# A change to a kernel

A Trainium2 kernel in Tile. Each change is traced through the code before it is run; then its result is given, and at the end why.

## The inputs

From the reference program:

~~~python
D_MODEL = 1024
BATCH = 1
SEQ = 256
DEPTH = 2
CONV_CH = D_MODEL // 4
CONV_WIDTH = 31
MOBA_HEADS = 4
MOBA_HEAD_DIM = D_MODEL // 16
MOBA_WIDTH = MOBA_HEADS * MOBA_HEAD_DIM
MOBA_BLOCK = 256
MOBA_TOPK = 3
MOBA_Q_CHUNK = 64
GLA_HEADS = 4
GLA_WIDTH = D_MODEL // 2
GLA_DV = GLA_WIDTH // GLA_HEADS
GLA_DK = GLA_DV // 2
GLA_GATE_RANK = 16
GLA_TAU = 16.0
GLA_CHUNK = 32
MIX_WIDTH = CONV_CH + MOBA_WIDTH + GLA_WIDTH
D_FF = 2816
FFN_CONV_WIDTH = 3
NORM_EPS = 1e-6
NEG_INF = -1e30
COL_A = 2 * CONV_CH
COL_B = 3 * MOBA_WIDTH
COL_C_Q = GLA_HEADS * GLA_DK
COL_C_K = GLA_HEADS * GLA_DK
COL_C_V = GLA_WIDTH
COL_C_G = GLA_GATE_RANK
COL_C_R = GLA_WIDTH
COL_C = COL_C_Q + COL_C_K + COL_C_V + COL_C_G + COL_C_R
IN_COLS = COL_A + COL_B + COL_C
CTX_LEN = 256
GRID_W = 64
HEAD_DIM = 64
N_HEADS = D_MODEL // HEAD_DIM
NA_HEADS = N_HEADS // 2
WA_HEADS = N_HEADS - NA_HEADS
WA_KV_HEADS = max(1, WA_HEADS // 4)
NA_KH = 8
NA_KW = 16
WA_WINDOW = 128
WA_BLOCK = 128
N_MOD = 9
def setup_inputs(seed=0):
    out = dict(first_inputs(seed))
    for name, value in second_inputs(seed + 1).items():
        if name != "x":
            out[name + "_2"] = value
    return out
def setup_inputs(seed=0):
    import zlib
    import numpy as np
    out = dict(_drawn_inputs(seed))
    spreads = {}
    factors = {'conv_b': 2.856,
     'conv_ln_b': 5.712,
     'ffn_conv_b': 2.914,
     'b_ada_2': 2.778,
     'norm_g_2': 8.0,
     'qk_norm_g_2': 8.0,
     'na_rpb_2': 8.0,
     'wa_sink_2': 8.0}
    for name, (base, spread) in spreads.items():
        noise = np.random.default_rng([zlib.crc32(name.encode()), seed]).standard_normal(out[name].shape)
        drawn = base * np.exp(spread * noise) if base else spread * noise
        out[name] = __import__('jax').numpy.asarray(drawn.astype(out[name].dtype))
    for name, factor in factors.items():
        out[name] = (out[name] * factor).astype(out[name].dtype)
    return out
~~~

## The kernel

This version passes the check below. Parts that the changes do not touch are left out, as marked.

~~~python
import math
from contextlib import ExitStack
import numpy as np
import concourse.bass as bass
import concourse.tile as tile
from concourse import mybir
from concourse._compat import with_exitstack
F32 = mybir.dt.float32
F32R = mybir.dt.float32r
BF16 = mybir.dt.bfloat16
I32 = mybir.dt.int32
AF = mybir.ActivationFunctionType
OP = mybir.AluOpType
AX = mybir.AxisListType
PSUM = bass.MemoryType.PSUM
DEPTH = 2
D = 1024
KT = 8
T1 = 256
T2 = 512
DFF = 2816
NFT = DFF // 128
MASKED = -(2.0 ** 100)
EPS = 1e-6
LN_EPS = 1e-5
def _offsets(sizes):
    cols, off = {}, 0
    for n, k in sizes:
        cols[n] = (off, k)
        off += k
    return cols, off
# ... lines 32 to 35 left out
NG1 = PV1["cw0"][0]
PV2, NPV2 = _offsets([(f"{n}{l}", k) for l in range(DEPTH) for n, k in (("ng", 24), ("qkg", 4))] +
                     [(f"{n}{l}", k) for l in range(DEPTH) for n, k in (("bada", 72), ("sink", 8))] + [("cc", 16)])
NG2 = PV2["bada0"][0]
CA, NCA = _offsets([("o256", 128), ("o128", 128), ("bt", 128), ("suf", 128), ("cmask", 4)])
C32, NC32 = _offsets([("o1024", 128), ("ident", 128), ("blk64", 128), ("perm", 128), ("cos", 256), ("sin", 256)])
CB, NCB = _offsets([("ident", 128), ("causal", 128), ("wa0", 256), ("wa1", 256)])
class Stream:
    def __init__(self, nc, raw, split, items, rb, hb):
        self.nc, self.raw, self.split, self.items = nc, raw, split, items
        self.rb, self.hb = rb, hb
        self.di = self.si = self.gi = self.ndone = 0
        self.raws, self.parts, self.lows = {}, {}, []
    def late(self):
        while self.lows:
            lo, r, h, n = self.lows.pop(0)
            self.nc.vector.tensor_tensor(lo[:, :n], r[:, :n], h[:, :n], op=OP.subtract)
    def fetch(self):
        while self.di < len(self.items) and self.di < self.si + self.rb - len(self.lows):
            src, n = self.items[self.di]
            r = self.raw.tile([128, 1024], F32, name="wraw", tag="wraw", bufs=self.rb)
            self.nc.sync.dma_start(r[:, :n], src)
            self.raws[self.di] = r
            self.di += 1
    def pump(self):
        nc = self.nc
        self.late()
        room = self.si + 2
        while True:
            self.fetch()
            if self.si in self.raws and self.si < min(room, self.ndone + self.hb):
                n = self.items[self.si][1]
                r = self.raws.pop(self.si)
                h = self.split.tile([128, 1024], F32R, name="wh", tag="wh", bufs=self.hb)
                lo = self.split.tile([128, 1024], F32R, name="wl", tag="wl", bufs=self.hb)
                nc.scalar.activation(h[:, :n], r[:, :n], AF.Copy)
                self.lows.append((lo, r, h, n))
                self.parts[self.si] = (h, lo, n)
                self.si += 1
                if len(self.lows) == self.rb:
                    self.late()
                continue
            break
    def get(self, width):
        while self.gi >= self.si:
            self.pump()
        if self.gi >= self.si - len(self.lows):
            self.late()
        h, lo, n = self.parts.pop(self.gi)
        self.gi += 1
        return (h[:, :n].rearrange("p (k f) -> p k f", f=width), lo[:, :n].rearrange("p (k f) -> p k f", f=width))
    def done(self, n=1):
        self.ndone += n
        self.pump()
@with_exitstack
def body(ctx: ExitStack, tc: tile.TileContext, A, out, stop=None):
    nc = tc.nc
    V, S, PE, G = nc.vector, nc.scalar, nc.tensor, nc.gpsimd
    ctx.enter_context(tc.manual_schedule())
    cp = ctx.enter_context(tc.tile_pool(name="cp", bufs=1))
    wk = ctx.enter_context(tc.tile_pool(name="wk", bufs=2))
    raw = ctx.enter_context(tc.tile_pool(name="raw", bufs=1))
    spl = ctx.enter_context(tc.tile_pool(name="spl", bufs=1))
    pools = {}
    def mm_bank():
        return pools["ps"].tile([128, 512], F32, name="mm", tag="mm", bufs=4)
    def ax_bank():
        return pools["ps"].tile([128, 512], F32, name="ax", tag="ax", bufs=pools["nax"])
    items = []
    def whole(ap, n=1024):
        for i in range(ap.shape[0]):
            items.append((ap[i], n))
    def down_items(ap, cuts):
        for d in range(8):
            k0 = 0
            for n in cuts:
                items.append((ap[d, :, k0 * 128:(k0 + n) * 128], n * 128))
                k0 += n
    for l in range(DEPTH):
        whole(A["w1in"][l])
# ... lines 116 to 118 left out
    for l in range(DEPTH):
        for j in range(2):
            if j == 1:
                whole(A["w2k"][l])
                for half in range(2):
                    k0 = 0
                    for n in (3, 3, 2):
                        items.append((A["w2v"][l, half, :, k0 * 320:(k0 + n) * 320], n * 320))
                        k0 += n
                whole(A["w2q"][l])
                whole(A["w2out"][l])
            for half in range(2):
                whole(A["w2up"][l, j, half])
                down_items(A["w2dn"][l, j, half], (6, 5))
    RB, HB = 3, 6
    ADA_M, ADA_F, TAPS = 2, 1, 3
    st = Stream(nc, raw, spl, items, rb=RB, hb=HB)
    S.preload_act_table_set("natural_log_exp_and_others")
    xres = cp.tile([128, KT, T2], F32, name="xres")
    for k in range(0, KT, 2):
        nc.sync.dma_start(xres[:, k:k + 2, T1:], A["xT"][:, k:k + 2, :])
    c32 = cp.tile([128, NC32], F32, name="c32")
    pv2 = cp.tile([128, NPV2], F32, name="pv2")
    cb = cp.tile([128, NCB], BF16, name="cbf")
    epst = cp.tile([128, 2], F32, name="epst")
    V.memset(epst[:, 0:1], EPS)
    V.memset(epst[:, 1:2], LN_EPS)
    def P(name, i=0, n=1):
        if name in PV2:
            return pv2[:, PV2[name][0] + i:PV2[name][0] + i + n]
        return pv1[:, PV1[name][0] + i:PV1[name][0] + i + n]
    def K(name):
        t, (o, k) = (c32, C32[name]) if name in C32 else (ca, CA[name])
        return t[:, o:o + k]
    def KB(name):
        o, k = CB[name]
        return cb[:, o:o + k]
    cs = cp.tile([128, KT, 2], F32, name="cs")
    arow = cp.tile([72, 2, 128], F32, name="arow")
    mods = [cp.tile([128, 2, 72], F32, name=f"mods{l}") for l in range(DEPTH)]
    gains = [cp.tile([128, 2, 3, 8], F32, name=f"gains{l}") for l in range(DEPTH)]
    gates = [cp.tile([128, 2, 3, 8], F32, name=f"gates{l}") for l in range(DEPTH)]
    NAG = 18
    class Ada:
        def __init__(self):
            self.u = 0
            self.loaded = 0
            self.n = DEPTH * NAG * KT
            self.tiles = {}
            self.bank = None
        def load(self):
            while self.loaded < self.n and self.loaded < self.u + 3:
                l, r = divmod(self.loaded, NAG * KT)
                g, k = divmod(r, KT)
                t = p1.tile([128, 512], F32, name="araw", tag="araw", bufs=3)
                nc.sync.dma_start(t, A["w2ada"][l, g, k])
                self.tiles[self.loaded] = t
                self.loaded += 1
        def fill(self, n):
            for _ in range(n):
                if self.u >= self.n:
                    return
                l, r = divmod(self.u, NAG * KT)
                g, k = divmod(r, KT)
                t = self.tiles.pop(self.u)
                if self.bank is None:
                    self.bank = pools["ps"].tile([128, 128], F32, name="adab", tag="adab", bufs=1)
                    V.memset(self.bank, 0.0)
                for j in range(4):
                    PE.matmul(self.bank[32 * j:32 * j + 2, :], cs[:, k, :], t[:, 128 * j:128 * j + 128],
                              start=(k == 0), stop=(k == KT - 1))
                if k == KT - 1:
                    row = wk.tile([128, 128], F32, name="adarow", tag="adarow", bufs=2)
                    S.activation(row, self.bank, AF.Copy)
                    for c in range(2):
                        G.dma_start(arow[4 * g:4 * g + 4, c, :], row[c:c + 97:32, :])
                    if g == NAG - 1:
                        self.finish(l)
                self.u += 1
                self.load()
        def finish(self, l):
            pt = ax_bank()
            for c in range(2):
                PE.transpose(pt[:, 72 * c:72 * c + 72], arow[:, c, :], K("ident")[:72, :72])
            m = mods[l]
            for c in range(2):
                V.tensor_tensor(m[:, c, :], pt[:, 72 * c:72 * c + 72], P(f"bada{l}", 0, 72), op=OP.add)
                for j in range(3):
                    V.scalar_tensor_tensor(gains[l][:, c, j, :], m[:, c, (3 * j + 1) * 8:(3 * j + 2) * 8], 1.0,
                                           P(f"ng{l}", 8 * j, 8), op0=OP.add, op1=OP.mult)
                    V.tensor_scalar(gates[l][:, c, j, :], m[:, c, (3 * j + 2) * 8:(3 * j + 3) * 8],
                                    0.5 if j != 1 else 1.0, None, op0=OP.mult)
        def upto(self, l):
            self.fill((l + 1) * NAG * KT - self.u)
    ada = Ada()
    tables = ["natural_log_exp_and_others"]
    def lnexp():
        if tables[0] is None:
            tables[0] = "natural_log_exp_and_others"
            S.preload_act_table_set(tables[0])
    def other():
        tables[0] = None
    def mm3(o, wh, wl, xh, xl, start, stop):
        PE.matmul(o, wh, xh, start=start, stop=False)
        PE.matmul(o, wh, xl, start=False, stop=False)
        PE.matmul(o, wl, xh, start=False, stop=stop)
    def rs_act(v, t, eps=0):
        w = pools["wk"].tile([128, pools["w"]], F32, name="w", tag="rw", bufs=2)
        lnexp()
        S.activation(w[:, :t], v, AF.Ln, bias=epst[:, eps:eps + 1])
        r = pools["wk"].tile([128, pools["w"]], F32, name="r", tag="r0", bufs=2)
        S.activation(r[:, :t], w[:, :t], AF.Exp, scale=-0.5)
        S.activation(w[:, :t], r[:, :t], AF.Square)
        return w, r
    def rs_dve(v, t, w, r, eps=0):
        V.scalar_tensor_tensor(w[:, :t], v, EPS if eps == 0 else LN_EPS, w[:, :t], op0=OP.add, op1=OP.mult)
        V.scalar_tensor_tensor(r[:, :t], w[:, :t], -3.0, r[:, :t], op0=OP.add, op1=OP.mult)
        return r
    def rs(v, t, eps=0):
        return rs_dve(v, t, *rs_act(v, t, eps), eps)
    def sumsq(acc, src, first):
        if first:
            S.activation(acc, src, AF.Square)
        else:
            q = sq_tile()
            S.activation(q[:, :256], src, AF.Square)
            V.tensor_tensor(acc, acc, q[:, :256], op=OP.add)
    def mean_rs(acc):
        v = ax_bank()
        PE.matmul(v[:, :256], K("o1024"), acc, start=True, stop=True)
        return rs(v[:, :256], 256)
    def sq_tile():
        return pools["wk"].tile([128, pools["w"]], F32, name="sq", tag="sq", bufs=3)
    def split2(h, lo, src):
        S.activation(h, src, AF.Copy)
        V.tensor_tensor(lo, src, h, op=OP.subtract)
    def new_acc(i=0):
        return wk.tile([128, 256], F32, name="acc", tag=f"acc{i}", bufs=1)
    def gemm_f(n, xh, xl, lo, hi):
        banks = []
        for i in range(0, n, 2):
            ch = [st.get(128) for _ in range(min(2, n - i))]
            bk = [mm_bank() for _ in ch]
            for k in range(KT):
                for b, (wh, wl) in zip(bk, ch):
                    mm3(b[:, :hi - lo], wh[:, k, :], wl[:, k, :], xh[:, k, lo:hi], xl[:, k, lo:hi],
                        k == 0, k == KT - 1)
            banks += bk
        return banks
    with ExitStack() as c1:
        p1 = c1.enter_context(tc.tile_pool(name="p1", bufs=1))
        pools["ps"] = c1.enter_context(tc.tile_pool(name="ps1", bufs=1, space=PSUM))
# ... lines 271 to 273 left out
        pv1 = p1.tile([128, NPV1], F32, name="pv1")
        ca = p1.tile([128, NCA], F32, name="ca")
        gmask = p1.tile([128, 128], I32, name="gmask")
# ... lines 277 to 292 left out
        def normed(gname, first=False):
            r = mean_rs(acc)
            xh = p1.tile([128, KT, T1], F32R, name="xh", tag="xh")
            xl = p1.tile([128, KT, T1], F32R, name="xl", tag="xl")
            ys = {}
            for k in range(KT + 1):
                if k < KT:
                    ys[k] = p1.tile([128, T1], F32, name="y", tag="y", bufs=3)
# ... lines 301 to 308 left out
        def add_res(d, bank):
            nonlocal acc
            V.tensor_tensor(xin[:, d, :], bank[:, :T1], xin[:, d, :], op=OP.add)
            if d == 0:
                acc = new_acc()
                S.activation(acc, xin[:, d, :], AF.Square)
                return
            q = sq_tile()
            S.activation(q[:, :T1], xin[:, d, :], AF.Square)
            behind.append(q)
            while len(behind) > (1 if d < 7 else 0):
                V.tensor_tensor(acc, acc, behind.pop(0)[:, :T1], op=OP.add)
        def mixer(mp, l):
            xh, xl = normed(f"gmix{l}", l == 0)
            gw = mp.tile([17, 256], F32, name="gw")
            nc.sync.dma_start(gw, A["gate"][l])
            pg = mp.tile([32, T1], F32, name="pg")
            G.memset(pg, 1.0)
            at = mp.tile([128, 4, 2, 128], F32, name="at")
            G.memset(at, 0.0)
            hc = mp.tile([128, 2, 30 + T1], F32, name="hc")
            G.memset(hc[:, :, 0:30], 0.0)
            S.preload_act_table_set("sigmoid_and_others")
            def glu(ct):
                bv, bg = gemm_f(2, xh, xl, 0, T1)
                sg = p1.tile([128, T1], F32, name="sg", tag="y", bufs=3)
                other()
                S.activation(sg, bg[:, :T1], AF.Sigmoid)
                V.tensor_tensor(hc[:, ct, 30:30 + T1], bv[:, :T1], sg, op=OP.mult)
                st.done(2)
# ... lines 339 to 348 left out
            acv = mp.tile([128, 2, T1], F32, name="acv")
            taps = [(j, ct) for j in range(31) for ct in range(2)]
            def conv(n):
                for _ in range(min(n, len(taps))):
                    j, ct = taps.pop(0)
                    w = P(f"cw{l}", 31 * ct + j)
                    if j == 0:
                        V.tensor_scalar(acv[:, ct, :], hc[:, ct, 0:T1], w, P(f"cb{l}", ct), op0=OP.mult, op1=OP.add)
                    else:
                        V.scalar_tensor_tensor(acv[:, ct, :], hc[:, ct, j:j + T1], w, acv[:, ct, :],
                                               op0=OP.mult, op1=OP.add)
            def ftile(ev, n=TAPS):
                bank = gemm_f(1, xh, xl, 0, T1)[0]
                ev(bank)
                st.done()
                ada.fill(ADA_M)
                conv(n)
            def vtiles(n, parts, width, dst, hooks):
                banks = [mm_bank() for _ in range(2)]
                k = 0
# ... lines 369 to 385 left out
            def pair(tag):
                return mp.tile([128, 512], F32, name=tag, tag=tag)
            def two(t):
                return t.rearrange("p (a b) -> p a b", a=2)
# ... lines 390 to 427 left out
            def within(par):
                a_ps[par] = ax_bank()
                r0, r1 = 64 * par, 64 * par + 64
                for dt in range(2):
                    for tt in range(2):
                        o = dt * 256 + tt * 128
                        PE.matmul(a_ps[par][:, o:o + 128], two(kg)[r0:r1, dt, tt * 128:tt * 128 + 128],
                                  two(qg)[r0:r1, dt, tt * 128:tt * 128 + 128], start=True, stop=True)
            def masked(par):
                m = bass.AP(tensor=gmask.tensor, offset=gmask.offset, ap=[list(gmask.ap[0]), [0, 2], [1, 128]])
                for dt in range(2):
                    V.copy_predicated(at[:, 2 * dt + par], m,
                                      a_ps[par][:, dt * 256:dt * 256 + 256].rearrange("p (t i) -> p t i", t=2))
            kdm = {}
            def parts(tt):
                kdm[tt] = mp.tile([128, 4, 256], F32, name="kdm", tag="kdm")
                for cc in range(4 if tt == 0 else 3):
                    S.activation(kdm[tt][:, cc, :], two(kd)[:, tt, :], AF.Copy, scale=K("cmask")[:, cc:cc + 1])
            pst, mnm = {}, {}
            def m_scores(h):
                j, r0, r1 = h // 2, 64 * (h % 2), 64 * (h % 2) + 64
                q, k = two(mq), two(mk)
                s_ps = ax_bank()
                PE.matmul(s_ps[:, 0:128], q[r0:r1, j, 0:128], k[r0:r1, j, 0:128], start=True, stop=False)
                PE.matmul(s_ps[:, 0:128], KB("ident"), KB("causal"), start=False, stop=True)
                PE.matmul(s_ps[:, 128:384], q[r0:r1, j, 128:256], k[r0:r1, j, :], start=True, stop=False,
                          skip_group_check=True)
                PE.matmul(s_ps[:, 256:384], KB("ident"), KB("causal"), start=False, stop=True, skip_group_check=True)
                pst[h] = s_ps
            MQ = ((0, 128), (128, 384))
            def m_soft(h):
                s_ps = pst[h]
                nm = wk.tile([128, 2], F32, name="nm", tag="nm", bufs=4)
                sm = wk.tile([128, 2], F32, name="sm", tag="sm", bufs=4)
                p = mp.tile([128, 384], F32, name="p", tag="mp", bufs=2)
                for q, (a, b) in enumerate(MQ):
                    V.tensor_reduce(nm[:, q:q + 1], s_ps[:, a:b], axis=AX.X, op=OP.max, negate=True)
                lnexp()
                for q, (a, b) in enumerate(MQ):
                    S.activation(p[:, a:b], s_ps[:, a:b], AF.Exp, bias=nm[:, q:q + 1], accum_out=sm[:, q:q + 1])
                pst[h] = (p, sm)
            def m_scale(h):
                p, sm = pst[h]
                V.reciprocal(sm, sm)
                for q, (a, b) in enumerate(MQ):
                    V.tensor_scalar(p[:, a:b], p[:, a:b], sm[:, q:q + 1], None, op0=OP.mult)
            def m_trans(h):
                p, _ = pst[h]
                t_ps = ax_bank()
                for i in range(3):
                    PE.transpose(t_ps[:, i * 128:i * 128 + 128], p[:, i * 128:i * 128 + 128], K("ident"))
                pst[h] = mp.tile([128, 384], F32, name="pt", tag="mpt", bufs=2)
                S.activation(pst[h], t_ps[:, 0:384], AF.Copy)
            mo = {}
            def m_av(j):
# ... lines 483 to 491 left out
                om = p1.tile([128, T1], F32, name="om", tag="u", bufs=4)
# ... lines 493 to 496 left out
            yh = mp.tile([128, KT, T1], F32R, name="yh")
            yl = mp.tile([128, KT, T1], F32R, name="yl")
            def m_mean(j):
                om, q = mo[j]
                v = ax_bank()
                PE.matmul(v[:, :T1], K("blk64"), q[:, :T1], start=True, stop=True)
                mo[j] = (om, v, rs_act(v[:, :T1], T1))
            def m_norm(j):
                om, v, (w, r) = mo[j]
                r = rs_dve(v[:, :T1], T1, w, r)
                y = p1.tile([128, T1], F32, name="y", tag="y", bufs=3)
                V.scalar_tensor_tensor(y, om, P(f"mobag{l}", j), r[:, :T1], op0=OP.mult, op1=OP.mult)
                split2(yh[:, 2 + j, :], yl[:, 2 + j, :], y)
# ... lines 510 to 514 left out
            vs = mp.tile([128, 2, 512], F32, name="vs")
            sta = mp.tile([128, 2, 8, 128], F32, name="sta")
            dps = {}
            def states(tt):
                for dt in range(2):
                    dps[dt] = ax_bank()
                    for cc in range(4 if tt == 0 else 3):
                        for par in range(2):
                            h = 2 * dt + par
                            PE.matmul(dps[dt][64 * par:64 * par + 64, cc * 128:cc * 128 + 128],
                                      kdm[tt][:, cc, h * 64:h * 64 + 64], vs[:, tt, h * 128:h * 128 + 128],
                                      start=True, stop=True, skip_group_check=True)
            def scan(tt):
                for cc in range(4 if tt == 0 else 3):
                    c = 4 * tt + cc
                    for dt in range(2):
                        d = dps[dt][:, cc * 128:cc * 128 + 128]
                        if c == 0:
                            V.tensor_copy(sta[:, dt, 1, :], d)
                        else:
                            V.scalar_tensor_tensor(sta[:, dt, c + 1, :], sta[:, dt, c, :],
                                                   two(eg)[:, dt, 32 * c + 31:32 * c + 32], d, op0=OP.mult, op1=OP.add)
# ... lines 537 to 564 left out
            def g_sq(par):
                s4 = wk.tile([128, 4], F32, name="s4", tag="s4", bufs=2)
# ... lines 567 to 571 left out
                w4 = wk.tile([128, 4], F32, name="w4", tag="w4", bufs=2)
                r4 = wk.tile([128, 4], F32, name="r4", tag="r4", bufs=2)
# ... lines 574 to 584 left out
            def g_trans(par):
                gps[par] = ax_bank()
                for i in range(4):
                    PE.transpose(gps[par][:, i * 128:i * 128 + 128], on[par][:, i * 128:i * 128 + 128], K("ident"))
            sr = mp.tile([128, 4, T1], F32, name="sr")
            def g_out(par):
                for dt in range(2):
                    h = 2 * dt + par
                    y = p1.tile([128, T1], F32, name="y", tag="y", bufs=3)
                    V.scalar_tensor_tensor(y, gps[par][:, dt * 256:dt * 256 + 256], P(f"glag{l}", h), sr[:, h, :],
                                           op0=OP.mult, op1=OP.mult)
                    split2(yh[:, 4 + h, :], yl[:, 4 + h, :], y)
            def rtile(j):
                ftile(lambda b: S.activation(sr[:, j, :], b[:, :T1], AF.Copy))
# ... lines 599 to 635 left out
            for ct in range(2):
                y = p1.tile([128, T1], F32, name="y", tag="y", bufs=3)
# ... lines 638 to 657 left out
        for l in range(DEPTH):
            with tc.tile_pool(name=f"mp{l}", bufs=1) as mp:
# ... lines 660 to 663 left out
            with ExitStack() as cf:
                fp = cf.enter_context(tc.tile_pool(name=f"fp{l}", bufs=1))
                xh, xl = normed(f"gffn{l}")
                hids = []
                def conv3(bank, t):
                    u = p1.tile([128, T1], F32, name="u", tag="u", bufs=4)
                    w = lambda j: P(f"fcw{l}", 3 * t + j)
                    S.activation(u, bank[:, :T1], AF.Identity, bias=P(f"fcb{l}", t), scale=w(2))
                    V.scalar_tensor_tensor(u[:, 1:], bank[:, 0:T1 - 1], w(1), u[:, 1:], op0=OP.mult, op1=OP.add)
                    V.scalar_tensor_tensor(u[:, 2:], bank[:, 0:T1 - 2], w(0), u[:, 2:], op0=OP.mult, op1=OP.add)
                    return u
                def pair_out(f, bg, bu):
                    ug = conv3(bg, 2 * f)
                    uu = conv3(bu, 2 * f + 1)
                    other()
                    S.activation(ug, ug, AF.Silu)
                    V.tensor_tensor(uu, ug, uu, op=OP.mult)
                    hh = fp.tile([128, T1], F32R, name="hh", tag=f"hh{f}")
                    hl = fp.tile([128, T1], F32R, name="hl", tag=f"hl{f}")
                    split2(hh, hl, uu)
                    hids.append((hh, hl))
                for f in range(2):
                    pair_out(f, *gemm_f(2, xh, xl, 0, T1))
                    st.done(2)
                for f in range(2, NFT):
                    b0 = gemm_f(1, xh, xl, 0, T1)[0]
                    st.done()
                    ada.fill(ADA_F)
                    b1 = gemm_f(1, xh, xl, 0, T1)[0]
                    pair_out(f, b0, b1)
                    st.done()
                    ada.fill(ADA_F)
                for d in range(8):
                    b = mm_bank()
                    k = 0
                    for _ in range(3):
# ... lines 700 to 703 left out
                        st.done()
                        ada.fill(ADA_F)
                    add_res(d, b)
            if stop == f"ffn{l}":
                nc.sync.dma_start(out, xin)
                return
        r = mean_rs(acc)
        ada.upto(DEPTH - 1)
        for k in range(KT):
            V.scalar_tensor_tensor(xres[:, k, T1:], xin[:, k, :], P("gfin", k), r[:, :T1], op0=OP.mult, op1=OP.mult)
        if stop == "block1":
            nc.sync.dma_start(out, xres[:, :, T1:])
            return
    p2 = ctx.enter_context(tc.tile_pool(name="p2", bufs=1))
    pools["ps"] = ctx.enter_context(tc.tile_pool(name="ps2", bufs=1, space=PSUM))
    pools["nax"] = 4
    pools["wk"], pools["w"] = p2, 512
    HALF = ((1, 0, T1), (0, T1, T2))
    accs = [None, None]
    waiting = []
    xh = p2.tile([128, KT, T2], F32R, name="xh2")
    xl = p2.tile([128, KT, T2], F32R, name="xl2")
    def sq_res(h, d):
        _, a, b = HALF[h]
        if d == 0:
            accs[h] = new_acc(h)
            S.activation(accs[h], xres[:, d, a:b], AF.Square)
            return
        q = sq_tile()[:, :256]
        S.activation(q, xres[:, d, a:b], AF.Square)
        waiting.append((h, q))
        while len(waiting) > (0 if d == 7 else 2):
            i, q = waiting.pop(0)
            V.tensor_tensor(accs[i], accs[i], q, op=OP.add)
    def add_res2(h, d, bank, l, j, lo):
        c, a, b = HALF[h]
        V.scalar_tensor_tensor(xres[:, d, a:b], bank[:, a - lo:b - lo], gates[l][:, c, j, d:d + 1], xres[:, d, a:b],
                               op0=OP.mult, op1=OP.add)
    def norm_half(h, l, j):
        c, a, b = HALF[h]
# ... lines 744 to 747 left out
        for k in range(KT + 1):
            if k < KT:
                y = ys[k] = p2.tile([128, 512], F32, name="y2", tag="t2", bufs=3)
                sh = mods[l][:, c, 24 * j + k:24 * j + k + 1]
                V.scalar_tensor_tensor(y[:, :256], xres[:, k, a:b], gains[l][:, c, j, k:k + 1], r[:, :256],
                                       op0=OP.mult, op1=OP.mult)
                S.activation(xh[:, k, a:b], y[:, :256], AF.Identity, bias=sh)
# ... lines 755 to 758 left out
    def first_group(n, lo, l, j):
# ... lines 760 to 774 left out
        return banks
    def down(d0, parts, rhs, l, j, lo, sq, hook):
        nk = sum(parts)
        hs = [h for h in range(2) if HALF[h][1] >= lo]
        end = sq is None
        split = sq and len(hs) == 2
        def fin(h, d, b):
            add_res2(h, d, b, l, j, lo)
            if sq:
                sq_res(h, d)
            if end:
                nc.sync.dma_start(out[:, d, :], xres[:, d, T1:])
        for d in range(d0, 6 if split else 8):
            b = mm_bank()
            k = 0
            for _ in parts:
                wh, wl = st.get(128)
                for kk in range(wh.shape[1]):
                    rh, rl = rhs(k, lo, T2)
                    mm3(b[:, :T2 - lo], wh[:, kk, :], wl[:, kk, :], rh, rl, k == 0, k == nk - 1)
                    k += 1
                if k < nk:
                    st.done()
            for h in hs:
                fin(h, d, b)
            st.done()
        if not split:
            hook()
            return
        ch = {d: [st.get(128) for _ in parts] for d in (6, 7)}
        banks = {d: mm_bank() for d in (6, 7)}
        for h in range(2):
            _, a, c = HALF[h]
            for d in (6, 7):
                k = 0
                for wh, wl in ch[d]:
                    for kk in range(wh.shape[1]):
                        if (h, d, k) == (1, 6, nk // 2):
                            hook()
                        rh, rl = rhs(k, a, c)
                        mm3(banks[d][:, a - lo:c - lo], wh[:, kk, :], wl[:, kk, :], rh, rl, k == 0, k == nk - 1)
                        k += 1
                fin(h, d, banks[d])
                if h == 1:
                    st.done(len(parts))
    NH = NFT // 2
    def ffn2(fp, l, j, lo, hook):
        t = T2 - lo
        end = (l, j) == (DEPTH - 1, 1)
        def pair_out(bg, bu):
            g = p2.tile([128, 512], F32, name="g2", tag="t2", bufs=3)
            other()
            S.activation(g[:, :t], bg[:, :t], AF.Silu)
            V.tensor_tensor(g[:, :t], g[:, :t], bu[:, :t], op=OP.mult)
            hh = fp.tile([128, 512], F32R, name="hh2", tag="hh2", bufs=NH + 1)
            hl = fp.tile([128, 512], F32R, name="hl2", tag="hl2", bufs=NH + 1)
            split2(hh[:, :t], hl[:, :t], g[:, :t])
            return hh, hl
        for half in range(2):
            hids = []
            f0 = 0
            if half == 0:
                banks = first_group(4, lo, l, 2 * j)
                for i in range(2):
                    hids.append(pair_out(banks[2 * i], banks[2 * i + 1]))
                    st.done(2)
                f0 = 2
            for _ in range(f0, NH):
                b0 = gemm_f(1, xh, xl, lo, T2)[0]
                st.done()
                b1 = gemm_f(1, xh, xl, lo, T2)[0]
                hids.append(pair_out(b0, b1))
                st.done()
            if half == 1 and not end:
                lnexp()
            down(0, (6, 5), lambda k, a, b: (hids[k][0][:, a - lo:b - lo], hids[k][1][:, a - lo:b - lo]), l, 2 * j, lo,
                 False if half == 0 else None if end else True, hook if half == 1 else (lambda: None))
    def attention(ap, l, hook):
        last = l == DEPTH - 1
        qlo = T1 if last else 0
        t = T2 - qlo
        qkg = ap.tile([128, 2], F32, name="qkg")
        for i in range(2):
            V.tensor_scalar(qkg[:, i:i + 1], P(f"qkg{l}", 2 * i), 0.125, None, op0=OP.mult)
        kT = ap.tile([128, 5, T2], F32, name="kT")
        va = ap.tile([128, 4, 640], F32, name="va")
        def qk_norm(bank, t, gain, dst, rope):
# ... lines 862 to 865 left out
            def mean():
                state["v"] = ax_bank()
                PE.matmul(state["v"][:, :t], K("blk64"), q[:, :t], start=True, stop=True)
                state["rs"] = rs_act(state["v"][:, :t], t)
            def mul():
                r = rs_dve(state["v"][:, :t], t, *state["rs"])
                V.tensor_tensor(dst, dst, r[:, :t], op=OP.mult)
            xd = dst[:, t - 256:t]
            def turn():
                state["p"] = ax_bank()
                PE.matmul(state["p"][:, :256], K("perm"), xd, start=True, stop=True)
                V.tensor_tensor(xd, xd, K("cos"), op=OP.mult)
            def add():
                a = p2.tile([128, 512], F32, name="rp", tag="t2", bufs=3)
                V.tensor_tensor(a[:, :256], state["p"][:, :256], K("sin"), op=OP.mult)
                V.tensor_tensor(xd, xd, a[:, :256], op=OP.add)
            return [mean, mul] + ([turn, add] if rope else [])
        banks = first_group(4, 0, l, 1)
        for i in range(4):
# ... lines 885 to 894 left out
        def k_start(i):
            kn[i] = qk_norm(kT[:, i, :], T2, P(f"qkg{l}", 1 if i < 4 else 3), kT[:, i, :], i == 4)
        for i in range(5):
            todo += [lambda i=i: k_start(i)] + [lambda i=i, s=s: kn[i][s]() for s in range(2 if i < 4 else 4)]
        def side(n):
            for _ in range(min(n, len(todo))):
                todo.pop(0)()
        for half in range(2):
# ... lines 903 to 921 left out
        def load_bias(j, hh):
            if j < 4:
                tb = ap.tile([128, 2, 256], F32, name="rpb", tag="rpb", bufs=3)
                G.dma_start(tb, A["rpb"][l, 2 * j + hh])
                rpb[j, hh] = tb
# ... lines 927 to 946 left out
        def soft(u):
            na = u.j < 4
            u.nm = wk.tile([128, 2], F32, name="nm", tag="nm", bufs=4)
            u.sm = wk.tile([128, 2], F32, name="sm", tag="sm", bufs=4)
            u.p = ap.tile([128, 512], F32, name="p2", tag="p2", bufs=3)
# ... lines 952 to 960 left out
            if not na:
                u.es = wk.tile([128, 2], F32, name="es", tag="es", bufs=4)
                S.activation(u.es[:, :n], u.nm[:, :n], AF.Exp, bias=sink)
        def scale(u):
            n = len(u.segs)
            if u.j >= 4:
                V.tensor_tensor(u.sm[:, :n], u.sm[:, :n], u.es[:, :n], op=OP.add)
            V.reciprocal(u.sm[:, :n], u.sm[:, :n])
            for i, (a, b) in enumerate(u.segs):
                V.tensor_scalar(u.p[:, a:b], u.p[:, a:b], u.sm[:, i:i + 1], None, op0=OP.mult)
        def trans(u):
# ... lines 972 to 974 left out
            if u.qt is None:
                pt = ap.tile([128, 2, 256], F32, name="ptc", tag="ptc", bufs=2)
# ... lines 977 to 979 left out
            else:
                if u.qt == 0:
                    pts[u.j, u.hh, "x"] = ap.tile([128, 4, 256], F32, name="ptx", tag="ptx", bufs=2)
# ... lines 983 to 988 left out
        def vcol(j, hh):
            return (2 * j + hh) * 64 if j < 4 else 512 + hh * 64
        ys = ap.tile([128, 6, T2], F32, name="yatt")
# ... lines 992 to 1006 left out
        def products():
            for j in range(8):
# ... lines 1009 to 1014 left out
                qT = ap.tile([128, 512], F32, name="qT", tag="qT", bufs=3)
# ... lines 1016 to 1038 left out
        def run(n):
            for _ in range(n):
                if next(gen, None) == "wait":
                    return
        for _ in range(8):
# ... lines 1044 to 1085 left out
        for _ in range(4):
            tick(None, 2)
        for _ in gen:
# ... lines 1089 to 1094 left out
    for l in range(DEPTH):
        last = l == DEPTH - 1
        qlo = T1 if last else 0
        with tc.tile_pool(name=f"f{l}0", bufs=1) as fp:
# ... lines 1099 to 1102 left out
        with tc.tile_pool(name=f"at{l}", bufs=1) as ap:
# ... lines 1104 to 1107 left out
        with tc.tile_pool(name=f"f{l}1", bufs=1) as fp:
# ... lines 1109 to 1112 left out
def _cols(v):
    return np.ascontiguousarray(v.reshape(-1, 128).T)
def _tiles(w, width=128):
    k, n = w.shape
    return np.ascontiguousarray(
        w.reshape(k // 128, 128, n // width, width).transpose(2, 1, 0, 3)).reshape(n // width, 128, -1)
# ... lines 1119 to 1148 left out
def na_index():
    q = (np.arange(128)[:, None] + 128 * np.arange(2)[None])[..., None]
    k = np.arange(256)
    row = k // 64 - q // 64 + 7
    qc, kc = q % 64, k % 64
    c0 = np.clip(qc - 8, 0, 48)
    return row, np.where((kc >= c0) & (kc < c0 + 16), kc - qc + 15, 31)
def pack(i):
# ... lines 1157 to 1163 left out
    for l in range(DEPTH):
# ... lines 1165 to 1170 left out
        c1[f"fcb{l}"] = _cols(g["ffn_conv_b"][l][fcols])
        c2[f"ng{l}"] = np.concatenate([_cols(g["norm_g_2"][l, j]) for j in range(3)], 1)
        c2[f"bada{l}"] = _cols(g["b_ada_2"][l])
        c2[f"qkg{l}"] = np.stack([np.tile(g["qk_norm_g_2"][l, j], 2) for j in range(4)], 1)
        c2[f"sink{l}"] = np.broadcast_to(g["wa_sink_2"][l][None], (128, 8))
    c1["gfin"] = _cols(g["final_g"])
    c2["cc"] = np.stack([_cols(g["c_2"][0]), _cols(g["c_ctx_2"])], 2).reshape(128, 16)
    a["pv1"], a["pv2"] = np.concatenate([c1[n] for n in PV1], 1), np.concatenate([c2[n] for n in PV2], 1)
    a["ca"], a["c32"], a["cbf"], a["gmask"] = constants()
    a["gate"] = np.stack([np.concatenate([g["gla_gate_w"][l], g["gla_gate_b"][l][None]], 0) for l in range(DEPTH)])
    a["rpb"] = np.pad(g["na_rpb_2"], ((0, 0), (0, 0), (0, 0), (0, 1)), constant_values=MASKED)[(...,) + na_index()]
    w1 = []
    for l in range(DEPTH):
        w = g["w_in"][l]
        gq, gk, gv, gg, gr = 1280, 1536, 1792, 2304, 2320
        ft = lambda c: _tiles(w[:, c:c + 128])
        o = [ft(0), ft(256), ft(128), ft(384)]
        o += [_tiles(np.concatenate([w[:, gg:gg + 16], w[:, gq:gq + 112]], 1))]
        o += [ft(gq), ft(gq + 128), ft(gk), ft(gk + 128), ft(512), ft(768)]
        o += [_tiles(w[:, 1024:1280], 256).reshape(128, 2, 1024).transpose(1, 0, 2)]
        o += [_tiles(w[:, gv:gv + 512], 512).reshape(128, 4, 1024).transpose(1, 0, 2)]
        o += [ft(640), ft(896), _tiles(w[:, gr:gr + 512])]
        w1.append(np.concatenate(o, 0))
    a["w1in"] = np.stack(w1)
    a["w1out"] = np.stack([_tiles(g["w_out"][l]) for l in range(DEPTH)])
    a["w1up"] = np.stack([_tiles(g["ffn_w_up"][l][:, fcols]) for l in range(DEPTH)])
    a["w1dn"] = np.stack([_tiles(g["ffn_w_down"][l]) for l in range(DEPTH)])
    h64 = np.arange(64)
    qcols = np.concatenate([np.arange(512)] + [512 + h * 64 + h64 for j in range(4) for h in (j, j + 4)])
    a["w2q"] = np.stack([_tiles(g["w_in_2"][l][:, qcols]) for l in range(DEPTH)])
    kcols = np.concatenate([np.arange(1024, 1536), np.arange(2048, 2176)])
    vcols = np.concatenate([np.arange(1536, 2048), np.arange(2176, 2304)])
    a["w2k"] = np.stack([_tiles(g["w_in_2"][l][:, kcols]) for l in range(DEPTH)])
    a["w2v"] = np.stack([_tiles(g["w_in_2"][l][:, vcols], 320) for l in range(DEPTH)])
    a["w2out"] = np.stack([_tiles(g["w_out_2"][l][qcols]) for l in range(DEPTH)])
    up, dn = [], []
    for l in range(DEPTH):
        for j in range(2):
            w = _tiles(g["w_ffn_up_2"][l, j][:, fcols])
            up.append(w.reshape(2, 22, 128, 1024))
            d = g["w_ffn_down_2"][l, j].reshape(2, DFF // 2, D)
            dn.append(np.stack([_tiles(d[h]) for h in range(2)]))
    a["w2up"] = np.stack(up).reshape(DEPTH, 2, 2, 22, 128, 1024)
    a["w2dn"] = np.stack(dn).reshape(DEPTH, 2, 2, 8, 128, 11 * 128)
    wa = g["w_ada_2"].reshape(DEPTH, 8, 128, 18, 512)
    a["w2ada"] = np.ascontiguousarray(wa.transpose(0, 3, 1, 2, 4))
    return a
_STOP = None
def kernel(**inputs):
    import concourse.bacc as _bacc
    from concourse.bass_utils import run_bass_kernel_spmd as _run
    nc = _bacc.Bacc("TRN2", target_bir_lowering=False, num_devices=1)
    arrays, aps = {}, {}
    for name, a in pack(inputs).items():
        a = np.ascontiguousarray(a)
        arrays[f"in_{name}"] = a
        aps[name] = nc.dram_tensor(f"in_{name}", a.shape, mybir.dt.from_np(a.dtype), kind="ExternalInput").ap()
    out = nc.dram_tensor("out_0", (128, KT, T1), F32, kind="ExternalOutput").ap()
    with tile.TileContext(nc) as tc:
        body(tc, aps, out, _STOP)
    r = _run(nc, [arrays], core_ids=[0])
    o = r.results[0]["out_0"]
    return np.ascontiguousarray(o.transpose(1, 0, 2).reshape(D, T1).T)[None]
~~~

## The check

Each version is built for the chip and then run in the instruction-level simulator with its race detector on. The run must end, and the outputs must be finite and agree with the reference within bounds. A version can fail by a data race, a semaphore race, a deadlock, NaN or inf, wrong values, a read of memory that it has not written, or a refusal by the build. The simulator fills memory that was never written with NaN and refuses most reads of bytes that still belong to an earlier tile. Tile gives a tile its slot at its first write; tiles of one tag take their slots in the order in which the code first writes them, while other ready work may be reordered; a deadlock over slots is found when the kernel is built.

## Change 1, to the kernel above

~~~diff
--- before.py
+++ after.py
@@ -52,7 +52,7 @@
             self.nc.vector.tensor_tensor(lo[:, :n], r[:, :n], h[:, :n], op=OP.subtract)
     def fetch(self):
         while self.di < len(self.items) and self.di < self.si + self.rb - len(self.lows):
-            src, n = self.items[self.di]
+            src, n, _ = self.items[self.di]
             r = self.raw.tile([128, 1024], F32, name="wraw", tag="wraw", bufs=self.rb)
             self.nc.sync.dma_start(r[:, :n], src)
             self.raws[self.di] = r
@@ -64,8 +64,13 @@
         while True:
             self.fetch()
             if self.si in self.raws and self.si < min(room, self.ndone + self.hb):
-                n = self.items[self.si][1]
+                _, n, use = self.items[self.si]
                 r = self.raws.pop(self.si)
+                if use is not None:
+                    use(r)
+                    self.parts[self.si] = None
+                    self.si += 1
+                    continue
                 h = self.split.tile([128, 1024], F32R, name="wh", tag="wh", bufs=self.hb)
                 lo = self.split.tile([128, 1024], F32R, name="wl", tag="wl", bufs=self.hb)
                 nc.scalar.activation(h[:, :n], r[:, :n], AF.Copy)
@@ -77,8 +82,14 @@
                 continue
             break
     def get(self, width):
-        while self.gi >= self.si:
-            self.pump()
+        while True:
+            while self.gi >= self.si:
+                self.pump()
+            if self.parts[self.gi] is not None:
+                break
+            self.parts.pop(self.gi)
+            self.gi += 1
+            self.ndone += 1
         if self.gi >= self.si - len(self.lows):
             self.late()
         h, lo, n = self.parts.pop(self.gi)
@@ -104,12 +115,12 @@
     items = []
     def whole(ap, n=1024):
         for i in range(ap.shape[0]):
-            items.append((ap[i], n))
+            items.append((ap[i], n, None))
     def down_items(ap, cuts):
         for d in range(8):
             k0 = 0
             for n in cuts:
-                items.append((ap[d, :, k0 * 128:(k0 + n) * 128], n * 128))
+                items.append((ap[d, :, k0 * 128:(k0 + n) * 128], n * 128, None))
                 k0 += n
     for l in range(DEPTH):
         whole(A["w1in"][l])
@@ -123,13 +134,19 @@
                 for half in range(2):
                     k0 = 0
                     for n in (3, 3, 2):
-                        items.append((A["w2v"][l, half, :, k0 * 320:(k0 + n) * 320], n * 320))
+                        items.append((A["w2v"][l, half, :, k0 * 320:(k0 + n) * 320], n * 320, None))
                         k0 += n
                 whole(A["w2q"][l])
                 whole(A["w2out"][l])
+            first = len(items)
             for half in range(2):
                 whole(A["w2up"][l, j, half])
                 down_items(A["w2dn"][l, j, half], (6, 5))
+            if l == 0:
+                n, span = ((40, 66), (32, 48))[j]
+                for i in range(n):
+                    items.insert(first + 8 + i * span // n + i,
+                                 (A["w2ada"][40 * j + i], 1024, lambda r, i=40 * j + i: cond(i, r)))
     RB, HB = 3, 6
     ADA_M, ADA_F, TAPS = 2, 1, 3
     st = Stream(nc, raw, spl, items, rb=RB, hb=HB)
@@ -159,27 +176,36 @@
     gains = [cp.tile([128, 2, 3, 8], F32, name=f"gains{l}") for l in range(DEPTH)]
     gates = [cp.tile([128, 2, 3, 8], F32, name=f"gates{l}") for l in range(DEPTH)]
     NAG = 18
+    conds = {}
+    def cond_start(pool):
+        c = conds["c"] = pool.tile([128, 2, D], F32, name="cbc")
+        conds["junk"] = pool.tile([128, D], BF16, name="junk")
+        for i in range(2):
+            nc.sync.dma_start(c[:, i, :], A["crow"][i:i + 1, :].to_broadcast([128, D]))
+            S.activation(c[:, i, :], c[:, i, :], AF.Silu)
+    def cond(i, r):
+        for c in range(2):
+            V.scalar_tensor_tensor(conds["junk"], r, 1.0, conds["c"][:, c, :], op0=OP.mult, op1=OP.mult,
+                                   accum_out=mods[1][:, c, i:i + 1])
     class Ada:
         def __init__(self):
             self.u = 0
             self.loaded = 0
-            self.n = DEPTH * NAG * KT
+            self.n = NAG * KT
             self.tiles = {}
             self.bank = None
         def load(self):
             while self.loaded < self.n and self.loaded < self.u + 3:
-                l, r = divmod(self.loaded, NAG * KT)
-                g, k = divmod(r, KT)
+                g, k = divmod(self.loaded, KT)
                 t = p1.tile([128, 512], F32, name="araw", tag="araw", bufs=3)
-                nc.sync.dma_start(t, A["w2ada"][l, g, k])
+                nc.sync.dma_start(t, A["w1ada"][g, k])
                 self.tiles[self.loaded] = t
                 self.loaded += 1
         def fill(self, n):
             for _ in range(n):
                 if self.u >= self.n:
                     return
-                l, r = divmod(self.u, NAG * KT)
-                g, k = divmod(r, KT)
+                g, k = divmod(self.u, KT)
                 t = self.tiles.pop(self.u)
                 if self.bank is None:
                     self.bank = pools["ps"].tile([128, 128], F32, name="adab", tag="adab", bufs=1)
@@ -193,23 +219,23 @@
                     for c in range(2):
                         G.dma_start(arow[4 * g:4 * g + 4, c, :], row[c:c + 97:32, :])
                     if g == NAG - 1:
-                        self.finish(l)
+                        self.finish()
                 self.u += 1
                 self.load()
-        def finish(self, l):
+        def finish(self):
             pt = ax_bank()
             for c in range(2):
                 PE.transpose(pt[:, 72 * c:72 * c + 72], arow[:, c, :], K("ident")[:72, :72])
-            m = mods[l]
-            for c in range(2):
-                V.tensor_tensor(m[:, c, :], pt[:, 72 * c:72 * c + 72], P(f"bada{l}", 0, 72), op=OP.add)
-                for j in range(3):
-                    V.scalar_tensor_tensor(gains[l][:, c, j, :], m[:, c, (3 * j + 1) * 8:(3 * j + 2) * 8], 1.0,
-                                           P(f"ng{l}", 8 * j, 8), op0=OP.add, op1=OP.mult)
-                    V.tensor_scalar(gates[l][:, c, j, :], m[:, c, (3 * j + 2) * 8:(3 * j + 3) * 8],
-                                    0.5 if j != 1 else 1.0, None, op0=OP.mult)
-        def upto(self, l):
-            self.fill((l + 1) * NAG * KT - self.u)
+            ada_out(0, [pt[:, 72 * c:72 * c + 72] for c in range(2)])
+    def ada_out(l, src):
+        m = mods[l]
+        for c in range(2):
+            V.tensor_tensor(m[:, c, :], src[c], P(f"bada{l}", 0, 72), op=OP.add)
+            for j in range(3):
+                V.scalar_tensor_tensor(gains[l][:, c, j, :], m[:, c, (3 * j + 1) * 8:(3 * j + 2) * 8], 1.0,
+                                       P(f"ng{l}", 8 * j, 8), op0=OP.add, op1=OP.mult)
+                V.tensor_scalar(gates[l][:, c, j, :], m[:, c, (3 * j + 2) * 8:(3 * j + 3) * 8],
+                                0.5 if j != 1 else 1.0, None, op0=OP.mult)
     ada = Ada()
     tables = ["natural_log_exp_and_others"]
     def lnexp():
@@ -708,7 +734,7 @@
                 nc.sync.dma_start(out, xin)
                 return
         r = mean_rs(acc)
-        ada.upto(DEPTH - 1)
+        ada.fill(ada.n)
         for k in range(KT):
             V.scalar_tensor_tensor(xres[:, k, T1:], xin[:, k, :], P("gfin", k), r[:, :T1], op0=OP.mult, op1=OP.mult)
         if stop == "block1":
@@ -821,6 +847,9 @@
     def ffn2(fp, l, j, lo, hook):
         t = T2 - lo
         end = (l, j) == (DEPTH - 1, 1)
+        if l == 0:
+            other()
+            cond_start(fp)
         def pair_out(bg, bu):
             g = p2.tile([128, 512], F32, name="g2", tag="t2", bufs=3)
             other()
@@ -845,6 +874,8 @@
                 b1 = gemm_f(1, xh, xl, lo, T2)[0]
                 hids.append(pair_out(b0, b1))
                 st.done()
+            if half == 1 and (l, j) == (0, 1):
+                ada_out(1, [mods[1][:, c, :] for c in range(2)])
             if half == 1 and not end:
                 lnexp()
             down(0, (6, 5), lambda k, a, b: (hids[k][0][:, a - lo:b - lo], hids[k][1][:, a - lo:b - lo]), l, 2 * j, lo,
@@ -1212,8 +1243,10 @@
             dn.append(np.stack([_tiles(d[h]) for h in range(2)]))
     a["w2up"] = np.stack(up).reshape(DEPTH, 2, 2, 22, 128, 1024)
     a["w2dn"] = np.stack(dn).reshape(DEPTH, 2, 2, 8, 128, 11 * 128)
-    wa = g["w_ada_2"].reshape(DEPTH, 8, 128, 18, 512)
-    a["w2ada"] = np.ascontiguousarray(wa.transpose(0, 3, 1, 2, 4))
+    wa = g["w_ada_2"]
+    a["w1ada"] = np.ascontiguousarray(wa[0].reshape(8, 128, 18, 512).transpose(2, 0, 1, 3))
+    a["w2ada"] = np.ascontiguousarray(wa[1].T).reshape(72, 128, D)
+    a["crow"] = np.stack([g["c_2"][0], g["c_ctx_2"]])
     return a
 _STOP = None
 def kernel(**inputs):
~~~

### Trace

1. The diff, hunk by hunk.
 - `fetch`: items become triples; tag `wraw`, 3 slots.
 - `pump`: an item with `use` calls `use(r)`, stores `None` in `parts` and advances `si`, with no `wh`/`wl`.
 - `get`: skips `None` parts, advancing `gi` and `ndone`.
 - `whole`, `down_items`, `w2v`: a third field, `None`.
 - Item list: 40 and 32 condition items inserted in the layer-0 FFNs of block 2.
 - `cond_start`, `cond`: tiles `cbc` and `junk`; accumulator outputs into `mods[1]`.
 - `Ada`: layer 0 only, reading `w1ada`; `finish` goes through `ada_out`.
 - `ada.upto` becomes `ada.fill(ada.n)`.
 - `ffn2`: `cond_start(fp)` at entry for `l == 0`; `ada_out(1, ...)` before the last down of (0, 1).
 - `pack`: `w1ada` (18,8,128,512), `w2ada` (72,128,1024), `crow` (2 rows).

2. Index bounds. `((40, 66), (32, 48))[j]` gives n=40, span=66 for j=0 and n=32, span=48 for j=1. `40 * j + i` runs 0..39, then 40..71. `w2ada` has 9216/128 = 72 tiles and `mods[1]` has 72 columns, so all are written once and none is out of range.

3. Insert positions. One FFN has 2·(22+16) = 76 weight items. The index is `first + 8 + i * span // n + i`. For j=0, i=0,1,2,3 give offsets 8, 10, 13, 15; i=20 gives 8+33+20 = 61; i=39 gives 8+64+39, in front of weight 72. For j=1 the last is i=31, 31·48//32 = 46, in front of weight 54. The step span/n is 1.65 or 1.5, so at least one weight stands between two condition items.

4. Can a condition item run before `conds["c"]` exists? On entry to `ffn2` no item from `first` on is done, so `ndone` is at most `first` and `si < ndone + 6` stops at `first + 6`. The first condition item is `first + 8`. An early `fetch` only loads its raw tile. This closes for both j; the j=1 call replaces `conds` with tiles of the new pool, and the j=0 items end before weight 72, so none uses the old tile later.

5. Does `get` always see a written `lo`? The test `self.gi >= self.si - len(self.lows)` assumed that `lows` are the newest `si` entries. With [weight A, condition] in one pump, `si` = A+2 and `lows` = [A], so a `get` at `gi` = A would miss `late()`. Can `gi` come that near?
 - Start: after 4 gets and two `done(2)`, relative `gi`=4, `ndone`=4, `si` at most 10. Items 8 (condition) and 9 (weight 8) are processed last; `gi` is 4.
 - Next: four single get/done pairs give `gi`=8, `si`=14. The get at 8 pops the condition item (`gi`=`ndone`=9) and takes 9; `done` gives `ndone`=10, and `room` lets `si` reach 16.
 - Middle: each get skips at most one condition item and each pump adds up to two, so `si` returns to `ndone + 6`. At a weight's get `si - gi` is at least 5, while `lows` hold entries at `si-2` or later.
 - Last: the split down takes weights 72..75 in a row, with one condition item before 72. From G: condition G, weights G+1..G+4, `si` = G+6. If `lows` = [75, next], the get at G+4 satisfies `gi >= si - 2` and calls `late()`. For j=1 no condition item is near.
 The flaw in the test is real but not reached. `first_group` is partly unseen, but weights 0..7 have no condition item among them.

6. Can `get` spin for ever? At most 4 parts are held, and skipped items raise `gi` and `ndone` together, so `ndone + 6` exceeds `gi`. `fetch` needs `di < si + 3 - len(lows)`, and `lows` is emptied at 3, so the next item is always fetched. No endless loop.

7. Raw slots. After [A, condition], `fetch` can load A+3 while A still awaits `late()`. Live tiles are A, A+2 and A+3: three, with A+1 free after `cond`. Even a load that waited for A would wait on a subtract needing only A's DMA and the ScalarE copy, neither of which is behind that load. No cycle.

8. Is `mods[1]` complete before `ada_out`? `ada_out(1, ...)` stands after the half-1 up loop, whose gets pass weight 59; condition items end before 54. All 72 `cond` calls thus come earlier in VectorE order, and Tile tracks the columns. `ada_out` then adds the bias in place and makes `gains[1]` and `gates[1]` before `down` calls the hook. Before `ada_out(1, ...)`, the printed readers use index `l` = 0.

9. Values. `w2ada[i][p, d]` is the weight from input d to output 128·i+p. The old path put column 512g+128j into row 4g+j and transposed, the same layout. `crow` order (c_2, c_ctx_2) matches `cc`. SiLU is applied in place after each broadcast load; the lines filling `cs` are left out. That `accum_out` is a sum over the free axis cannot be shown from a printed line; the call's shape intends it. `c_ctx_2` must be one-dimensional for `np.stack`; its definition is not printed.

10. Legality. Both VectorE inputs are fp32 SBUF tiles starting at partition 0, so the two-input quadrant hazard in the Trainium skill's VectorE page does not arise. The accumulator output is fp32; only the discarded `junk` is bf16. The skill gives VectorE fp32 internal compute, but does not say what a builder check makes of a bf16 main output beside it. The load of `crow` repeats its source only, which the skill's DMA page allows.

11. Space. `cbc` 8 KiB and `junk` 2 KiB raise `fp` from 2·12·2 = 48 to 58 KiB. The printed attention tiles alone, in a pool open at the same level, take: `kT` 10, `va` 10, `rpb` 6, `p2` 6, `ptc` 4, `ptx` 8, `yatt` 12, `qT` 6 = 62 KiB. The new peak stays below that.

12. `Ada` with n = 144 runs units 0..143 as before, finishing at the same unit; `arow`, `adab` and `ax` keep their uses. `fill(ada.n)` returns once done. `lnexp` after `other()` reloads its table.

13. Weighing. No printed line leads to a failure. The riskiest new access is the read of `lo` past an interleaved condition item, closed by `min(room, self.ndone + self.hb)` with never two condition items adjacent. What remains is the builder's view of `accum_out` beside a bf16 output, and its reduction. The forecast is a pass.

Verdict before the run: it passes the check (chance of passing: 80 in 100).

### Result

The version passed the check.

## Why change 1 passed

A near version read memory that it had not written, or went out of bounds:

~~~text
RuntimeError: Attempt to read data for sbuf tensor mods1_84 (id: 14) accessed memory that's partially uninitialized
~~~

From that version to this one:

~~~diff
--- before.py
+++ after.py
@@ -144,7 +144,8 @@
                 down_items(A["w2dn"][l, j, half], (6, 5))
             if l == 0:
-                for i in range(36):
-                    items.insert(first + 8 + i * 62 // 36 + i,
-                                 (A["w2ada"][36 * j + i], 1024, lambda r, i=36 * j + i: cond(i, r)))
+                n, span = ((40, 66), (32, 48))[j]
+                for i in range(n):
+                    items.insert(first + 8 + i * span // n + i,
+                                 (A["w2ada"][40 * j + i], 1024, lambda r, i=40 * j + i: cond(i, r)))
     RB, HB = 3, 6
     ADA_M, ADA_F, TAPS = 2, 1, 3
~~~

The easiest place to break is the reading of `mods[1]` in `ada_out(1, [mods[1][:, c, :] for c in range(2)])`. Each column is written only when `pump` reaches its condition item, so all 72 must be issued before that line.

In FFN (0, 1) the order is 22 up, 16 down, 22 up, 16 down weights; the up loop before `ada_out` ends with weight 59. Here `n, span = ((40, 66), (32, 48))[j]` puts the last item, 31·48//32 = 46, in front of weight 54. The gets that reach weight 59 must pass it. VectorE then has every `cond` before `ada_out`.

The near version used 36 items over 62 in both FFNs. Its last, 35·62//36 = 60, stood before weight 68, past the loop. After weight 59, 31 condition items have been passed and `self.ndone + self.hb` admits at most two more, so columns 69 to 71 were unwritten at the read. That fits "partially uninitialized" on `mods1`; the message names the tensor but not the reader, so `ada_out` is the likely one.

The rule, write before read, comes from the message and the check. Whether a chip would read stale bytes there is not run.

The trace in hindsight. The forecast was right. Step 8 decided it: gets pass weight 59 and condition items end before 54, the very margin the near version lacked. Step 13 ranked the `lo` read as riskiest; step 5's account of it recounts correctly. Step 7 is false in "a subtract needing only A's DMA and the ScalarE copy": it also needs a free `wl` slot, which earlier matmuls release; its no-cycle finding stands in the result. The result settles, for build and simulator, the doubts of steps 9, 10 and 13: the bf16 `junk` beside `accum_out`, its reduction, and the shape of `c_ctx_2`. Steps 5 and 9 rested partly on left-out lines, `first_group` and the filling of `cs`.

To carry over. When work is interleaved into a prefetched weight stream, find the weight before which the last inserted item stands and compare it with the last weight taken before the result is read; lookahead covers only a few items.
